# A change to a kernel

A Trainium2 kernel in Tile. Each change is traced through the code before it is run; then its result is given, and at the end why.

## The inputs

From the reference program:

~~~python
D_MODEL = 1024
BATCH = 1
SEQ = 256
DEPTH = 2
DEC_BATCH = 1
DEC_SEQ = 1024
PAST_LEN = 256
GRID_W = 64
N_MIXERS = 2
MIX_WIDTH = D_MODEL
DA_HEADS = 8
DA_DH = 64
DA_DV = 2 * DA_DH
DA_IN = 2 * DA_HEADS * 2 * DA_DH + DA_HEADS * DA_DV + MIX_WIDTH
MLA_HEADS = 8
MLA_Q_LORA = 384
MLA_KV_LORA = 256
MLA_NOPE = 128
MLA_ROPE = 64
MLA_DV = 128
MLA_IN = MLA_Q_LORA + MLA_KV_LORA + MLA_ROPE + MIX_WIDTH
ROPE_THETA = 10000.0
NORM_EPS = 1e-6
Q_BLOCK = 128
kernel_name = 'diffmla_prefix_diffusion_step'
F32 = jnp.float32
_drawn_inputs = setup_inputs
def setup_inputs(seed: int = 0) -> dict:
    key = jax.random.key(seed)
    ks = iter(jax.random.split(key, 32))
    n_diff = (DEPTH + 1) // 2
    n_mla = DEPTH // 2
    def nrm(shape, scale=1.0):
        return jax.random.normal(next(ks), shape, F32) * scale
    def gain(shape):
        return 1.0 + nrm(shape, 0.05)
    return {
        'x_prompt': nrm((BATCH, SEQ, D_MODEL)),
        'x_sample': nrm((DEC_BATCH, DEC_SEQ, D_MODEL)),
        'cache_diff_k': nrm((DEC_BATCH, n_diff, PAST_LEN, DA_HEADS, 2, DA_DH)),
        'cache_diff_v': nrm((DEC_BATCH, n_diff, PAST_LEN, DA_HEADS, DA_DV)),
        'cache_mla_ckv': nrm((DEC_BATCH, n_mla, PAST_LEN, MLA_KV_LORA)),
        'cache_mla_kpe': nrm((DEC_BATCH, n_mla, PAST_LEN, MLA_ROPE)),
        'c': nrm((DEC_BATCH, D_MODEL)),
        'c_ctx': nrm((D_MODEL,)),
        'w_ada': nrm((DEPTH, D_MODEL, 3 * D_MODEL), 0.5 * D_MODEL ** -0.5),
        'b_ada': nrm((DEPTH, 3 * D_MODEL), 0.01),
        'g_pre': gain((DEPTH, D_MODEL)),
        'g_post': gain((DEPTH, D_MODEL)),
        'w_out': nrm((DEPTH, MIX_WIDTH, D_MODEL), MIX_WIDTH ** -0.5),
        'da_w_in': nrm((n_diff, D_MODEL, DA_IN), D_MODEL ** -0.5),
        'da_lam_q1': nrm((n_diff, DA_DH), 0.1),
        'da_lam_k1': nrm((n_diff, DA_DH), 0.1),
        'da_lam_q2': nrm((n_diff, DA_DH), 0.1),
        'da_lam_k2': nrm((n_diff, DA_DH), 0.1),
        'da_g_sub': gain((n_diff, DA_DV)),
        'mla_w_in': nrm((n_mla, D_MODEL, MLA_IN), D_MODEL ** -0.5),
        'mla_g_qa': gain((n_mla, MLA_Q_LORA)),
        'mla_w_qb': nrm((n_mla, MLA_Q_LORA, MLA_HEADS * (MLA_NOPE + MLA_ROPE)), MLA_Q_LORA ** -0.5),
        'mla_g_kva': gain((n_mla, MLA_KV_LORA)),
        'mla_w_kvb': nrm((n_mla, MLA_KV_LORA, MLA_HEADS * (MLA_NOPE + MLA_DV)), MLA_KV_LORA ** -0.5),
    }
def setup_inputs(seed=0):
    import zlib
    import numpy as np
    out = dict(_drawn_inputs(seed))
    spreads = {}
    factors = {'cache_mla_kpe': 3.976,
     'b_ada': 2.78,
     'g_post': 2.84,
     'da_lam_q1': 200.0,
     'da_lam_k1': 2.86,
     'da_lam_q2': 2.905,
     'da_g_sub': 4.059,
     'mla_g_qa': 8.0}
    for name, (base, spread) in spreads.items():
        noise = np.random.default_rng([zlib.crc32(name.encode()), seed]).standard_normal(out[name].shape)
        drawn = base * np.exp(spread * noise) if base else spread * noise
        out[name] = __import__('jax').numpy.asarray(drawn.astype(out[name].dtype))
    for name, factor in factors.items():
        out[name] = (out[name] * factor).astype(out[name].dtype)
    return out
~~~

## The kernel

This version passes the check below. Parts that the changes do not touch are left out, as marked.

~~~python
from contextlib import ExitStack
import concourse.bass as bass
import concourse.tile as tile
from concourse import mybir
from concourse.masks import make_identity
from concourse._compat import with_exitstack
F32 = mybir.dt.float32
F32R = mybir.dt.float32r
BF16 = mybir.dt.bfloat16
AF = mybir.ActivationFunctionType
ALU = mybir.AluOpType
AX = mybir.AxisListType
PSUM = bass.MemoryType.PSUM
DRAM = bass.MemoryType.DRAM
P = 128
D = 1024
KC = 8
H = 8
EPS = 1e-6
NPAIR = 5
CTXP = 4
class Ctx:
    pass
class Feeder:
    def __init__(self, gen):
        self.gen = gen
        self.done = 0.0
    def to(self, ns):
        while self.done < ns:
            v = next(self.gen, None)
            if v is None:
                return
            self.done += v
class Later:
    def __init__(self, every):
        self.every = every
        self.n = 0
        self.queue = []
    def add(self, gen, delay, key=None):
        self.queue.append((self.n + delay, gen, key))
    def tick(self):
        self.n += 1
        if self.n % self.every == 0 and self.queue and self.queue[0][0] <= self.n:
            self.step()
    def step(self):
        if next(self.queue[0][1], self) is self:
            self.queue.pop(0)
            return False
        return True
    def finish(self, key):
        while any(k == key for _, _, k in self.queue):
            self.step()
def drain(gen):
    for _ in gen:
        pass
def f32(ap):
# ... lines 57 to 63 stand in the diff
    QO, QE, KS, VS = (3, 3, 6, 7), (2, 4, 7, 11), (3, 5, 6, 6), (6, 7, 8, 9, 10, 10, 12)
    HD, HE, ND = 44, 3, 12
    HL = (1, 2, 3, 5, 6, 7)
    AC = 215.0
    WARM = 12
    DP, DT = 1, 3
    ORDER = (0, 1, CTXP, 2, 3)
    OUT0, OUT1 = ((0, 1, CTXP), (2, 3)), (tuple(range(NPAIR)),)
    ORD1 = OUT0[0] + OUT0[1]
    FEV, FOD, FX = (0.4, 0.4, 0.6, 1.0, 2.0, 0.4), (0.1, 0.1, 0.2, 0.3, 0.3, 0.1), (0.0, 0.0, 1.0, 1.6, 0.5, 0.6)
    def __init__(self, tc, I, O):
        self.tc = tc
        self.nc = tc.nc
        self.I = I
        self.O = O
        self.n = 0
    def t(self, pool, shape, tag, dt=F32, bufs=None):
        self.n += 1
        kw = {} if bufs is None else {"bufs": bufs}
        return pool.tile(list(shape), dt, tag=tag, name=f"{tag}_{self.n}", **kw)
    @staticmethod
    def x_pair(pr, lat, ctx):
        rows = lat[0, pr * 256:(pr + 1) * 256] if pr < CTXP else ctx[0]
        return rows.rearrange("(t p) n -> p t n", p=P)
    def constants(self, cp, tmp, ps):
        nc, I = self.nc, self.I
        rb = self.t(tmp, [96, P], "rb")
        vecs = [I["c"][0], I["c_ctx"], I["g_pre"][0], I["g_pre"][1], I["g_post"][0], I["g_post"][1]]
        for i, v in enumerate(vecs):
            nc.scalar.dma_start(rb[8 * i:8 * i + 8, :], v.rearrange("(a p) -> a p", p=P))
        nc.scalar.dma_start(rb[48:96, :], I["b_ada"].rearrange("l (a p) -> (l a) p", p=P))
        idt = self.t(tmp, [P, P], "idt")
        make_identity(nc, idt)
        self.identr = self.t(cp, [P, P], "identr", F32R)
        nc.vector.tensor_copy(self.identr, idt)
        self.ident = f32(self.identr)
        self.mhalf = self.t(cp, [P, 2], "mhalf")
        nc.gpsimd.memset(self.mhalf, -0.5)
        pt = self.t(ps, [P, 512], "pj")
        nc.tensor.transpose(pt[:, 0:96], rb, self.ident[:96, :96])
        self.cols = self.t(cp, [P, 12, 8], "cols")
        nc.vector.tensor_copy(self.cols, pt[:, 0:96].rearrange("p (a b) -> p a b", b=8))
        th = self.t(cp, [P, 2, 8], "th")
        nc.scalar.activation(th, self.cols[:, 0:2, :], AF.Tanh, scale=0.5)
        cc = self.t(cp, [P, 2, 8], "cc")
        nc.vector.tensor_scalar(out=cc, in0=self.cols[:, 0:2, :], scalar1=0.5, scalar2=0.0,
                                op0=ALU.mult, op1=ALU.add)
        self.silc = self.t(self.ac, [P, 8, 32], "silc")
        nc.gpsimd.memset(self.silc, 0.0)
        nc.vector.scalar_tensor_tensor(out=self.silc[:, :, 0:2].rearrange("p k c -> p c k"), in0=th, scalar=1.0,
                                       in1=cc, op0=ALU.add, op1=ALU.mult)
        self.sel = self.t(self.ac, [P, 2], "sel")
        nc.vector.reduce_sum(out=self.sel, in_=idt.rearrange("p (j c) -> p c j", j=4)[:, 0:2, :], axis=AX.X)
        self.ada = [self.t(cp, [P, 3, 8, 2], f"ada{l}") for l in range(2)]
    def lam_consts(self, cp, tmp, xp):
        nc, I = self.nc, self.I
        lv = self.t(xp, [P, D], "x", bufs=10)[:, 0:256].rearrange("p (a d) -> p a d", a=4)
        for i, n in enumerate(["da_lam_q1", "da_lam_k1", "da_lam_q2", "da_lam_k2"]):
            nc.sync.dma_start(lv[:, i, :], I[n][0].partition_broadcast(P))
        pr = self.t(tmp, [P, 2, 64], "lampr")
        nc.vector.tensor_tensor(out=pr[:, 0, :], in0=lv[:, 0, :], in1=lv[:, 1, :], op=ALU.mult)
        nc.vector.tensor_tensor(out=pr[:, 1, :], in0=lv[:, 2, :], in1=lv[:, 3, :], op=ALU.mult)
        s = self.t(cp, [P, 2], "lams")
        nc.vector.reduce_sum(out=s, in_=pr, axis=AX.X)
        e = self.t(cp, [P, 2], "lame")
        nc.scalar.activation(e, s, AF.Exp)
        self.neglam = self.t(cp, [P, 1], "neglam")
        nc.vector.scalar_tensor_tensor(out=self.neglam, in0=e[:, 1:2], scalar=-0.2, in1=e[:, 0:1],
                                       op0=ALU.add, op1=ALU.subtract)
        mx = self.t(cp, [P, 1], "lammx")
        nc.vector.reduce_max(out=mx, in_=s, axis=AX.X)
        cl = self.t(cp, [P, 1], "lamcl")
        nc.vector.tensor_scalar(out=cl, in0=mx, scalar1=0.0, scalar2=40.0, op0=ALU.max, op1=ALU.min)
        self.negl = self.t(cp, [P, 2], "negl")
        nc.vector.memset(self.negl[:, 1:2], 0.0)
        nc.vector.tensor_scalar(out=self.negl[:, 0:1], in0=cl, scalar1=-1.0, scalar2=0.0, op0=ALU.mult, op1=ALU.add)
        gs = self.t(tmp, [P, 1], "gsub")
        nc.sync.dma_start(gs, I["da_g_sub"][0].unsqueeze(1))
        self.gsub = self.t(cp, [P, 1], "gsub4")
        nc.vector.tensor_scalar(out=self.gsub, in0=gs, scalar1=0.4, scalar2=0.0, op0=ALU.mult, op1=ALU.add)
    def ada_bias(self, pool):
# ... lines 145 to 147 left out
        for l in range(2):
            nc.vector.tensor_scalar(out=self.bias1[:, 3 * l + 1, :], in0=self.cols[:, 7 + 3 * l, :], scalar1=1.0,
                                    scalar2=1.0, op0=ALU.add, op1=ALU.mult)
# ... lines 151 to 153 left out
    def ada_item(self, l, ch, pj, pool, mtag):
        W = self.I["w_ada"][l].rearrange("(kc p) n -> p kc n", p=P)
        def load():
            ws = [self.t(self.wp, [P, 512], ("wh", "wl")[k % 2]) for k in range(KC)]
# ... lines 158 to 191 left out
    def ada_put(self, l, sec, k0, src):
        nc = self.nc
        n = src.shape[1]
        o = self.ada[l][:, sec, k0:k0 + n, :]
        br = lambda v: v.unsqueeze(2).to_broadcast([P, n, 2])
        nc.vector.tensor_tensor(out=o, in0=src, in1=br(self.bias1[:, 3 * l + sec, k0:k0 + n]), op=ALU.add)
        if sec > 0:
            nc.vector.tensor_tensor(out=o, in0=o, in1=br(self.cols[:, (2 if sec == 1 else 4) + l, k0:k0 + n]),
                                    op=ALU.mult)
    def rstd(self, pool, ss, n, width=1, tag="rs"):
        nc = self.nc
        v = self.t(pool, [P, width], tag + "v")
        nc.vector.tensor_scalar(out=v, in0=ss, scalar1=1.0 / n, scalar2=EPS, op0=ALU.mult, op1=ALU.add)
# ... lines 205 to 207 left out
    def norm_pair(self, xs, pool, sp):
        nc = self.nc
        n = len(xs[0])
        ss = self.t(sp, [P, n, 2], "ss")
        for i, pieces in enumerate(xs):
            for j, x in enumerate(pieces):
                nc.scalar.activation(self.t(pool, [P, D], "junk", BF16)[:, 0:x.shape[1]], x, AF.Square,
                                     accum_out=ss[:, j, i:i + 1])
        if n == 2:
            nc.vector.tensor_tensor(out=ss[:, 0, :], in0=ss[:, 0, :], in1=ss[:, 1, :], op=ALU.add)
        r = self.rstd(sp, ss[:, 0, :], D, 2)
        for i, pieces in enumerate(xs):
            for x in pieces:
                nc.vector.tensor_scalar(out=x, in0=x, scalar1=r[:, i:i + 1], scalar2=None, op0=ALU.mult)
# ... lines 222 to 227 left out
    def norm_pair_to_hT(self, xs, l, pair, big, pool, ps, pstag):
# ... lines 229 to 231 left out
        for kk in range(0, KC, 2):
            pt = self.t(ps, [P, 2, 256], pstag)
            for j in range(2):
                for i, pieces in enumerate(xs):
                    x, o = (pieces[0], 0) if len(pieces) == 1 or kk < 6 else (pieces[1], 6)
                    nc.tensor.transpose(pt[:, j, i * P:(i + 1) * P], x[:, (kk + j - o) * P:(kk + j - o + 1) * P],
                                        self.ident)
            for j in range(2):
                k = kk + j
# ... lines 241 to 243 left out
                nc.scalar.activation(full, pt[:, j, :], AF.Identity, scale=a, bias=s)
                nc.vector.tensor_copy(hh[:, k, :], full)
                nc.vector.tensor_tensor(out=hl[:, k, :], in0=full, in1=f32(hh[:, k, :]), op=ALU.subtract)
            yield kk
    def weights(self, W, cols, kb=2, ks=None):
        nc, wp = self.nc, self.wp
# ... lines 250 to 252 left out
        for k0 in range(*(ks or (0, nk)), kb):
            kn = min(kb, nk - k0)
            wh = self.t(wp, [P, kn, tot], "wh", F32R)
            wl = self.t(wp, [P, kn, tot], "wl", F32R)
            st = self.t(wp, [P, kn, tot], "wst", bufs=3)
# ... lines 258 to 261 left out
            nc.scalar.copy(wh, st)
# ... lines 263 to 270 left out
    def rope_inplace(self, pool, x, t0, g, eng, bufs=1):
# ... lines 272 to 277 left out
        eng.tensor_tensor(out=b[:, 0], in0=x2, in1=sin, op=ALU.mult)
        eng.tensor_tensor(out=b[:, 1], in0=x1, in1=sin, op=ALU.mult)
        eng.tensor_tensor(out=x1, in0=x1, in1=cos, op=ALU.mult)
        eng.tensor_tensor(out=x2, in0=x2, in1=cos, op=ALU.mult)
        eng.tensor_tensor(out=x1, in0=x1, in1=b[:, 0], op=ALU.subtract)
        eng.tensor_tensor(out=x2, in0=x2, in1=b[:, 1], op=ALU.add)
    def weights_x(self, W, cols):
        nc, wp = self.nc, self.wp
        nk = W.shape[1]
        out = []
        for k0 in range(0, nk, 2):
            kn = min(2, nk - k0)
            wh = self.t(wp, [P, 2, kn, P], "wh", F32R)
            wl = self.t(wp, [P, 2, kn, P], "wl", F32R)
            st = self.t(wp, [P, kn, 256], "wst", bufs=3)
# ... lines 293 to 298 left out
            nc.scalar.copy(vh, sv)
# ... lines 300 to 305 left out
    def l0_qk_item(self, kind, hp):
# ... lines 307 to 309 left out
        def put(src, x, t0, n, copy):
            hi = self.t(c.rp, [P, 512], "hi", F32R, bufs=4)[:, 0:n]
            lo = self.t(c.rp, [P, 512], "lo", F32R, bufs=4)[:, 0:n]
            copy(hi, src)
            nc.vector.tensor_tensor(out=lo, in0=src, in1=f32(hi), op=ALU.subtract)
            for j, v in ((0, hi), (1, lo)):
                nc.sync.dma_start(dst[2 * j + x][:, t0:t0 + n], f32(v))
        def turn(raw, t0):
# ... lines 318 to 321 left out
            for x in range(2):
                put(pt[:, x].rearrange("p t k -> p (t k)"), x, t0, 256, nc.scalar.copy)
        def gen(ws):
            if kind == "k":
                cr = self.t(c.stg, [P, 2, 256], "s")
                nc.sync.dma_start(cr, I["cache_diff_k"][0, 0, :, 2 * hp:2 * hp + 2].rearrange(
                    "(t p) h c d -> p t (h c d)", p=P))
                halves = self.t(c.stg, [P, 2, 256], "s")
# ... lines 330 to 332 left out
            for tg in range(2):
                hh, hl = self.hG[tg]
                r = []
                for x in range(2):
# ... lines 337 to 345 left out
                    nc.scalar.copy(r[x], ps)
# ... lines 347 to 350 left out
                for x in range(2):
                    nc.vector.tensor_tensor(out=m[x], in0=r[x], in1=sin, op=ALU.mult)
                    nc.vector.tensor_tensor(out=r[x], in0=r[x], in1=cos, op=ALU.mult)
# ... lines 354 to 375 left out
            if kind == "k":
                mixed, raw = (self.t(c.stg, [P, 2, 256], "s") for _ in range(2))
                nc.scalar.copy(mixed, ps)
# ... lines 379 to 385 left out
            else:
                for x in range(2):
                    put(ps[:, x, :], x, 1024, 256, nc.scalar.copy)
                yield 360
        return lambda: self.weights_x(W, [((0 if kind == "q" else 1024) + hp * 256, 256)]), gen
    def l0_tok_item(self, kind, hp, each=None):
        nc, I, c = self.nc, self.I, self.c
        W = I["da_w_in"][0].rearrange("(kc p) n -> p kc n", p=P)
        def gen(ws):
            for pr in range(NPAIR):
# ... lines 396 to 409 left out
                else:
                    g = self.t(c.stg, [P, 2, 256], "s")
                    nc.scalar.activation(g, ps, AF.Tanh, scale=0.5)
                    nc.vector.scalar_tensor_tensor(out=g, in0=g, scalar=1.0, in1=ps, op0=ALU.add, op1=ALU.mult)
                    nc.sync.dma_start(self.gdram[pr].rearrange("(t p) n -> p t n", p=P)[:, :, hp * 256:(hp + 1) * 256],
# ... lines 415 to 421 left out
    def l0_split_v(self, hp, src, slot):
        nc, c = self.nc, self.c
        hi, lo = (self.t(c.stg, [P, 2, 256], "s", F32R) for _ in range(2))
        nc.scalar.copy(hi, src)
        nc.vector.tensor_tensor(out=lo, in0=src, in1=f32(hi), op=ALU.subtract)
        for o, v in zip(self.vd[hp], (hi, lo)):
            nc.sync.dma_start(o[:, slot:slot + 2, :], f32(v))
    def l0_cached_v(self, hp):
        cr = self.t(self.c.stg, [P, 2, 256], "s")
# ... lines 431 to 433 left out
    def l0_put_v(self, hp, pr, ps):
        nc = self.nc
        self.l0_split_v(hp, ps, 2 * pr if pr < CTXP else 10)
        if pr == CTXP:
            raw = self.t(self.c.stg, [P, 2, 256], "s")
            nc.scalar.copy(raw, ps)
# ... lines 440 to 457 left out
    def l0_load_v(self, h):
# ... lines 459 to 461 left out
        for t, src in zip(v, self.vd[h // 2]):
            nc.sync.dma_start(f32(t), src[:, :, o:o + P])
        return v
    def l0_load_q(self, h, pr):
# ... lines 466 to 468 left out
        for o in range(2):
            for b in range(4):
                src = self.qsd[h // 2][b ^ 2 * o][r:r + 64, pr * 256:(pr + 1) * 256]
                nc.sync.dma_start(f32(q)[32 * b:32 * b + 32, :, o, :], src.rearrange("(c d) t -> d c t", c=2))
        return q
    def l0_scores(self, u, q, ks):
        nc, c = self.nc, self.c
        kl = ks
        if u.pr == CTXP:
# ... lines 478 to 489 left out
            nc.vector.scalar_tensor_tensor(out=bias.rearrange("p (i c) -> p i c", i=2),
                                           in0=m.rearrange("p (i c) -> p i c", i=2), scalar=-0.125,
                                           in1=self.negl.unsqueeze(1).to_broadcast([P, 2, 2]),
                                           op0=ALU.mult, op1=ALU.add)
            e = self.t(c.ep, [P, 1280], "e")
            for j in range(4):
                nc.scalar.activation(e[:, j * 256:(j + 1) * 256], S[:, j, :], AF.Exp, bias=bias[:, j:j + 1],
                                     scale=0.125, accum_out=u.Z[:, j:j + 1])
# ... lines 498 to 502 left out
        u.Z = self.t(c.st, [P, 2], "Z")
        mA = self.t(c.st, [P, 2], "mA")
        u.zA = self.t(c.st, [P, 2], "zA")
        st = lambda cc, o: q[:, cc, o, u.i * P:(u.i + 1) * P]
        A = []
        for cc in range(2):
            S = self.t(c.sp, [P, 1024], "S")
            for so in (0, 512):
                for o in range(2):
                    nc.tensor.matmul(S[:, so:so + 512], st(cc, o), kl[cc][:, so:so + 512], start=(o == 0),
                                     stop=(o == 1))
            nc.vector.reduce_max(out=mA[:, cc:cc + 1], in_=S, axis=AX.X)
            A.append(S)
            yield
        mid = self.t(c.pj, [P, 2, 256], "pj")
        for cc in range(2):
            for o in range(2):
                nc.tensor.matmul(mid[:, cc, :], st(cc, o), kl[cc][:, 1024:1280], start=(o == 0), stop=(o == 1))
        nc.vector.reduce_max(out=m, in_=mid, axis=AX.X)
        nc.vector.tensor_tensor(out=m, in0=m, in1=mA, op=ALU.max)
        nc.vector.scalar_tensor_tensor(out=bias, in0=m, scalar=-0.125, in1=self.negl, op0=ALU.mult, op1=ALU.add)
        u.es = [self.t(c.ep, [P, 1280], "e") for _ in range(2)]
        for cc in range(2):
            nc.scalar.activation(u.es[cc][:, 0:1024], A[cc], AF.Exp, bias=bias[:, cc:cc + 1], scale=0.125,
                                 accum_out=u.zA[:, cc:cc + 1])
            nc.scalar.activation(u.es[cc][:, 1024:1280], mid[:, cc, :], AF.Exp, bias=bias[:, cc:cc + 1],
                                 scale=0.125, accum_out=u.Z[:, cc:cc + 1])
        yield
    def l0_weigh(self, u):
        nc, c = self.nc, self.c
        Z = u.Z
        if u.pr == CTXP:
            rz = self.t(c.st, [P, 4], "rzx", bufs=1)
            nc.vector.reciprocal(rz, Z)
            cf = self.t(c.st, [P, 2], "cfx", bufs=1)
            nc.vector.scalar_tensor_tensor(out=cf, in0=Z[:, 0:4:2], scalar=self.neglam, in1=rz[:, 1:4:2],
                                           op0=ALU.mult, op1=ALU.mult)
            for i in range(2):
                w = u.es[:, (2 * i + 1) * 256:(2 * i + 2) * 256]
                nc.vector.scalar_tensor_tensor(out=w, in0=w, scalar=cf[:, i:i + 1],
                                               in1=u.es[:, 2 * i * 256:(2 * i + 1) * 256], op0=ALU.mult, op1=ALU.add)
            u.rz = [rz[:, 0:1], rz[:, 2:3]]
            return
        nc.vector.tensor_tensor(out=Z, in0=Z, in1=u.zA, op=ALU.add)
        rz = self.t(c.st, [P, 2], "rz", bufs=6)
        nc.vector.reciprocal(rz, Z)
        cf = self.t(c.st, [P, 1], "cf")
        nc.vector.scalar_tensor_tensor(out=cf, in0=Z[:, 0:1], scalar=self.neglam, in1=rz[:, 1:2],
                                       op0=ALU.mult, op1=ALU.mult)
        e0, w = u.es
        for c0, cn in u.groups:
            sl = slice(c0 * P, (c0 + cn) * P)
            nc.vector.scalar_tensor_tensor(out=w[:, sl], in0=w[:, sl], scalar=cf, in1=e0[:, sl],
                                           op0=ALU.mult, op1=ALU.add)
        u.rz = [rz[:, 0:1]]
        u.e = w
    def l0_turn_ctx(self, u):
        nc, c = self.nc, self.c
        u.pth, u.ptl = ([self.t(c.pt, [P, 2, 256], f"pt{x}2", F32R)] for x in "hl")
        tp = self.t(c.tp, [P, 2, 256], "pj")
        for i in range(2):
            for j in range(2):
                o = (2 * i + 1) * 256 + j * P
                nc.tensor.transpose(tp[:, j, i * P:(i + 1) * P], u.es[:, o:o + P], self.ident)
        nc.scalar.copy(u.pth[0], tp)
        nc.vector.tensor_tensor(out=u.ptl[0], in0=tp, in1=f32(u.pth[0]), op=ALU.subtract)
    def p_transpose(self, u):
        nc, c = self.nc, self.c
        for g, (c0, cn) in enumerate(u.groups):
            tp = self.t(c.tp, [P, 4, P], c.ttag)
            for j in range(cn):
                nc.tensor.transpose(tp[:, j, :], u.e[:, (c0 + j) * P:(c0 + j + 1) * P], self.ident)
            hi = u.pth[g][:, 0:cn, u.i * P:(u.i + 1) * P]
            nc.scalar.copy(hi, tp[:, 0:cn, :])
            nc.vector.tensor_tensor(out=u.ptl[g][:, 0:cn, u.i * P:(u.i + 1) * P], in0=tp[:, 0:cn, :], in1=f32(hi),
                                    op=ALU.subtract)
            yield
    def l0_values(self, u, rz, vh, vl, feed):
        nc, c = self.nc, self.c
        h, pr = u.h, u.pr
# ... lines 583 to 588 stand in the diff
            self.mm3(pv[:, 0:256], (vh[:, vs, :], vl[:, vs, :]), (u.pth[g][:, j, :], u.ptl[g][:, j, :]),
                     ch == 0, ch == nch - 1)
        oT = self.t(c.st, [P, 256], "oT", bufs=1)
        nc.scalar.copy(oT, pv[:, 0:256])
        feed()
        for i in range(2):
# ... lines 595 to 609 stand in the diff
        for h in range(H):
            for pr in range(NPAIR):
                nch = 10 if pr < CTXP else 2
                groups = [(g, min(4, nch - g)) for g in range(0, nch, 4)]
                for i in range(2):
                    u = Ctx()
                    u.h, u.pr, u.i, u.groups = h, pr, i, groups
                    units.append(u)
        return units
    def l0_units(self):
        units = []
        for h in range(H):
            for pr in self.ORDER:
                for i in range(2 if pr < CTXP else 1):
                    u = Ctx()
                    u.h, u.pr, u.i, u.groups = h, pr, i, [(0, 4), (4, 4), (8, 2)]
                    u.first = len(units) % 9 == 0
                    units.append(u)
        return units
    def pt_tiles(self, u, prev):
        c = self.c
        if u.i == 0:
            u.pth = [self.t(c.pt, [P, 4 if i < 2 else 2, 256], f"pth{i}", F32R) for i in range(len(u.groups))]
            u.ptl = [self.t(c.pt, [P, 4 if i < 2 else 2, 256], f"ptl{i}", F32R) for i in range(len(u.groups))]
        else:
            u.pth, u.ptl = prev.pth, prev.ptl
# ... lines 636 to 651 stand in the diff
        if pr not in self.yT:
            self.yT[pr] = self.big_pair(self.yG, pr)
        hh, hl = self.yT[pr]
        pt = self.t(c.pj, [P, 2, 256], "pj")
        for j in range(2):
            for i in range(2):
                nc.tensor.transpose(pt[:, j, i * P:(i + 1) * P], y[:, i, j * P:(j + 1) * P], self.ident)
        nc.scalar.activation(hh[:, 2 * kk:2 * kk + 2, :], pt, AF.Copy, scale=self.gsub)
        nc.vector.scalar_tensor_tensor(out=hl[:, 2 * kk:2 * kk + 2, :], in0=pt, scalar=self.gsub,
                                       in1=f32(hh[:, 2 * kk:2 * kk + 2, :]), op0=ALU.mult, op1=ALU.subtract)
        yield 440
    def gate_y_item(self, hp, more):
        self.gated = -1
        def each(pr):
# ... lines 666 to 672 stand in the diff
                    if 0 <= n - j < len(gs):
                        next(gs[n - j], None)
                return 440 if n >= 2 else 0
            n = cnt = 0
            for v in self.chain([(lambda: ws, gate)] + more):
                cnt += 1
                while n < len(at) and cnt >= at[n]:
                    v += step(n)
                    n += 1
                yield v
            for n in range(n, len(gs) + 2):
                yield step(n)
        return load, gen
    def l0_items(self):
        c = self.c
        self.yT, self.yG, self.rest = {}, {}, []
        mods = [(0, 4), (0, 5)] + [(1, j) for j in range(6)]
        def item(x):
            k, j = x[0], int(x[1])
            if k in "qk":
                return self.l0_qk_item(k, j), 32 * 693 + 16 * 360 + (880 if k == "k" else 0)
            if k == "a":
                return self.ada_item(*mods[j], lambda: c.pj, lambda: c.stg, "s"), KC * self.AC + 600
            if k == "y":
                more = [item(f"a{n}") for n in self.YA]
                return self.gate_y_item(j, [it for it, _ in more]), 80 * 360 + 15 * 440 + sum(t for _, t in more)
            return self.l0_tok_item(k, j), 80 * 360
        return [item(x) for x in (self.P1 + " " + self.P2).split()]
    def l0_heads(self, items):
        c = self.c
        n1 = len(self.P1.split())
        T1, T2 = (sum(t for _, t in w) for w in (items[:n1], items[n1:]))
        feeder = Feeder(self.chain([it for it, _ in items]))
        feeder.to(T1 - 1)
        units = self.l0_units()
        qs = {}
        ks, vs = {0: self.l0_load_k(0)}, {}
        def load_q(n):
            if n < len(units) and units[n].i == 0:
                u = units[n]
                qs[u.h, u.pr] = self.l0_load_q(u.h, u.pr)
        for n in range(3):
            load_q(n)
        vs[0] = self.l0_load_v(0)
        yield
        def scores(n):
            if n >= len(units):
                return iter(())
            u = units[n]
            return self.l0_scores(u, qs[u.h, u.pr], ks[u.h])
        base, acc, total = T1, [0.0], [T2]
        weight = 4 * sum(self.FEV) + 4 * sum(self.FOD) + sum(self.FX)
        def feed(w):
            acc[0] += w
            feeder.to(base + min(1.0, acc[0] / (8 * weight)) * total[0])
        feeder.to(base + 2000)
        drain(scores(0))
        feeder.to(base + 8000)
        drain(scores(1))
        self.l0_weigh(units[0])
        feeder.to(base + 12000)
        base, total[0] = base + 12000, T2 - 12000
        post, yc, ylist = iter(()), None, [0, 1, 2, CTXP, 3]
        for n, u in enumerate(units):
            h, j = u.h, n % 9
            f = self.FX if u.pr == CTXP else self.FOD if u.i else self.FEV
            if yc:
                next(yc)
            if j == 0 and h:
                vs[h] = self.l0_load_v(h)
            if j == 2 and h + 1 < H:
                ks[h + 1] = self.l0_load_k(h + 1)
            load_q(n + 3)
            sc = scores(n + 2)
            if u.pr < CTXP:
                self.pt_tiles(u, units[n - 1])
                turns = self.p_transpose(u)
                next(sc, None)
                for w in f[:2]:
                    next(turns)
# ... lines 753 to 767 left out
            if u.i or u.pr == CTXP:
                rz = u.rz * 1 if u.pr == CTXP else units[n - 1].rz + u.rz
                post = self.l0_values(u, rz, *vs[h], lambda: feed(f[4]))
# ... lines 771 to 776 left out
            if h == H - 1 and j >= 6 and ylist[0] < CTXP and self.gated >= min(CTXP, ylist[0] // 2 * 2 + 1):
                if ylist[0] < 2 or j == 8:
                    yc = self.y_chunk(ylist.pop(0), 3)
# ... lines 780 to 786 left out
    def gp_rows(self, out, l, cond, ps, pstag):
        nc = self.nc
        for half in range(2):
# ... lines 790 to 793 left out
            pv = pt.rearrange("p a b -> p (a b)")
            for o, a, b in ([(out[0][:, 0:512], 0, 512)] if half == 0 else
                            [(out[0][:, 512:768], 0, 256), (out[1], 256, 512)]):
                nc.scalar.copy(o, pv[:, a:b])
# ... lines 798 to 801 left out
    def out_items(self, l, groups, yT, zp, pool, sp, pj, gps, after):
# ... lines 803 to 805 left out
        def item(n, prs):
            def gen(ws):
                for pr in prs:
# ... lines 809 to 812 left out
                    ss = sss[pr]
                    yh, yl = yT[pr]
                    for tiles in [(0,), (1,)] if l and n == 3 and pr == NPAIR - 1 else [(0, 1)]:
# ... lines 816 to 821 left out
                        for i in tiles:
                            nc.scalar.activation(self.t(pool, [P, D], "junk", BF16)[:, 0:256], ps[:, i, :], AF.Square,
                                                 accum_out=ss[:, n, i:i + 1])
                        zn = zs[pr][:, :, n * 256:(n + 1) * 256] if n < 3 else None
                        if n < 3 and gp is None:
                            nc.scalar.copy(zn, ps)
                        elif n < 3:
                            nc.vector.tensor_tensor(
                                out=zn, in0=ps, op=ALU.mult,
                                in1=gp[0][:, n * 256:(n + 1) * 256].unsqueeze(1).to_broadcast([P, 2, 256]))
                        if n == 2:
                            for j in (1, 2):
                                nc.vector.tensor_tensor(out=ss[:, 0, :], in0=ss[:, 0, :], in1=ss[:, j, :], op=ALU.add)
                            nc.vector.tensor_scalar(out=ss[:, 0, :], in0=ss[:, 0, :], scalar1=1.0 / D,
                                                    scalar2=EPS, op0=ALU.mult, op1=ALU.add)
                        after(n, pr, tiles, (zs[pr], ps, ss, gp))
# ... lines 838 to 841 left out
    def residual(self, zz, tiles, x0, xt, gp, pool, sp):
        nc = self.nc
        z, ps, ss, scaled = zz
        lo, hi = tiles[0], tiles[-1] + 1
        v = self.t(sp, [P, 2], "rsv")[:, 0:hi - lo]
        nc.vector.scalar_tensor_tensor(out=v, in0=ss[:, 3, lo:hi], scalar=1.0 / D, in1=ss[:, 0, lo:hi],
                                       op0=ALU.mult, op1=ALU.add)
        r = self.t(sp, [P, 2], "rs")[:, 0:hi - lo]
        nc.gpsimd.tensor_tensor(out=r, in0=v, in1=self.mhalf[:, 0:hi - lo], op=ALU.pow)
        for i in tiles:
            ri = r[:, i - lo:i - lo + 1]
            tmp = self.t(pool, [P, 256], "ztmp")
            nc.vector.scalar_tensor_tensor(out=tmp, in0=ps[:, i, :], scalar=ri, in1=gp[1],
                                           op0=ALU.mult, op1=ALU.mult)
            nc.vector.tensor_tensor(out=xt[:, i, :], in0=xt[:, i, :], in1=tmp, op=ALU.add)
            if scaled is None:
                nc.vector.scalar_tensor_tensor(out=z[:, i, :], in0=z[:, i, :], scalar=ri, in1=gp[0],
                                               op0=ALU.mult, op1=ALU.mult)
                nc.vector.tensor_tensor(out=z[:, i, :], in0=z[:, i, :], in1=x0[i], op=ALU.add)
            else:
                nc.vector.scalar_tensor_tensor(out=z[:, i, :], in0=z[:, i, :], scalar=ri, in1=x0[i],
                                               op0=ALU.mult, op1=ALU.add)
# ... lines 864 to 880 left out
    def split_T(self, ps, pstag, srcs, out, nb):
        nc = self.nc
        for b0 in range(0, nb, 2):
            bn = min(2, nb - b0)
            pt = self.t(ps, [P, 2, 256], pstag)
            for b in range(bn):
                for i, src in enumerate(srcs):
                    nc.tensor.transpose(pt[:, b, i * P:(i + 1) * P], src[:, (b0 + b) * P:(b0 + b + 1) * P], self.ident)
            hi = out[:, 0, b0:b0 + bn, :]
            nc.scalar.copy(hi, pt[:, 0:bn, :])
            nc.vector.tensor_tensor(out=out[:, 1, b0:b0 + bn, :], in0=pt[:, 0:bn, :], in1=f32(hi), op=ALU.subtract)
            yield
    def row_norm(self, x, n, grow, sp, pool, tag, w):
        nc = self.nc
        ss = self.t(sp, [P, 1], "ss")
        junk = self.t(pool, [P, w], tag, BF16)
        nc.scalar.activation(junk[:, 0:n], x, AF.Square, accum_out=ss)
        r = self.rstd(sp, ss, n)
        nc.vector.scalar_tensor_tensor(out=x, in0=x, scalar=r, in1=grow, op0=ALU.mult, op1=ALU.mult)
    def l1_items(self, c1, c2, later, switch):
# ... lines 901 to 906 left out
        def ev_kva(pr, ps):
            raw = self.t(c1.pool, [P, 2, 256], "kva", bufs=2)
            nc.scalar.copy(raw, ps)
# ... lines 910 to 918 left out
        def second():
            m.qaT = [self.t(c2.mp, [P, 2, 3, 256], f"qaT{p}", F32R) for p in range(NPAIR)]
            c2.gq = self.t(c2.pool, [P, 384], "gq")
            nc.sync.dma_start(c2.gq, I["mla_g_qa"][0].partition_broadcast(P))
            c2.qa = [self.t(c2.pool, [P, 2, 384], f"qa{p}") for p in range(NPAIR)]
        def kp_split(kpe, slot):
# ... lines 925 to 927 left out
            def store():
# ... lines 929 to 933 left out
                nc.scalar.copy(m.kpA[:, slot * P:(slot + 2) * P], pt[:, 0, :])
# ... lines 935 to 937 left out
        def ev_q2(pr, ps):
# ... lines 939 to 941 left out
            nc.scalar.copy(c2.qa[pr][:, :, 256:384], ps[:, :, 0:128])
# ... lines 943 to 953 left out
        def ev_q1(pr, ps):
            qa = c2.qa[pr]
            nc.scalar.copy(qa[:, :, 0:256], ps)
# ... lines 957 to 960 left out
        def gate_item(h):
            def gen(ws):
                yield None
                for s in range(0, NPAIR, 2):
                    n = min(2, NPAIR - s)
# ... lines 966 to 974 left out
                    nc.scalar.activation(g, ps[:, 0:n, :], AF.Tanh, scale=0.5)
                    nc.scalar.activation(gh, ps[:, 0:n, :], AF.Copy, scale=0.5)
                    nc.vector.scalar_tensor_tensor(out=g, in0=g, scalar=1.0, in1=gh, op0=ALU.add, op1=ALU.mult)
# ... lines 978 to 981 left out
        def qpe_item(g):
            def gen(ws):
# ... lines 984 to 986 left out
                def table(pr):
                    rt = self.t(self.wp, [P, 2, 256], "wst", bufs=3)
                    nc.sync.dma_start(rt, I["ropeT"][:, :, pr * 256:(pr + 1) * 256])
                    return rt
                for pr in range(NPAIR):
# ... lines 992 to 1003 left out
                    if pr < CTXP:
# ... lines 1005 to 1007 left out
                        nc.scalar.copy(r, ps)
                        nc.vector.tensor_tensor(out=t, in0=r, in1=sin, op=ALU.mult)
                        nc.vector.tensor_tensor(out=r, in0=r, in1=cos, op=ALU.mult)
                        nc.vector.tensor_tensor(out=r[:, 0, :], in0=r[:, 0, :], in1=t[:, 1, :], op=ALU.subtract)
                        nc.vector.tensor_tensor(out=r[:, 1, :], in0=r[:, 1, :], in1=t[:, 0, :], op=ALU.add)
                    nc.scalar.copy(hi, r)
# ... lines 1014 to 1028 left out
    def l1_kn(self, h, out):
# ... lines 1030 to 1036 left out
        for s in range(0, 6, 2):
# ... lines 1038 to 1042 left out
            for o, a, b in ([(kl[:, :, s * 256:(s + 2) * 256], 0, 2)] if s < 4 else
                            [(kl[:, :, 1024:1280], 0, 1), (kx, 1, 2)]):
                src = ps[:, a:b, :].rearrange("p a b -> p (a b)")
                nc.scalar.copy(o[:, 0, :], src)
                nc.vector.tensor_tensor(out=o[:, 1, :], in0=src, in1=f32(o[:, 0, :]), op=ALU.subtract)
            yield 1310
    def l1_qn(self, h, out):
# ... lines 1050 to 1054 left out
        for s in range(0, NPAIR, 2):
            ps = self.l1_ps("q")
            for j in range(min(2, NPAIR - s)):
# ... lines 1058 to 1060 left out
            for j in range(min(2, NPAIR - s)):
                q = self.t(c.qn, [P, 2, 256], f"qn{s + j}", F32R)
                nc.scalar.copy(q[:, 0, :], ps[:, j, :])
# ... lines 1064 to 1066 left out
    def l1_v(self, h, out):
# ... lines 1068 to 1074 left out
        for s in range(6):
# ... lines 1076 to 1082 left out
            nc.scalar.copy(hi, ps)
# ... lines 1084 to 1091 left out
    def l1_scores(self, u, kn, qn, qpe):
# ... lines 1093 to 1104 left out
        Z = self.t(c.st, [P, 2], "Z")
# ... lines 1106 to 1122 left out
        nc.vector.tensor_scalar(out=bias, in0=m1, scalar1=-sc, scalar2=0.0, op0=ALU.mult, op1=ALU.add)
        if lat:
            nc.scalar.activation(e[:, 0:nm], S, AF.Exp, bias=bias, scale=sc, accum_out=Z[:, 0:1])
        nc.scalar.activation(e[:, nm:nk], mid, AF.Exp, bias=bias, scale=sc, accum_out=Z[:, 1:2])
# ... lines 1127 to 1129 left out
        rz = self.t(c.st, [P, 1], "rz")
        nc.vector.reciprocal(rz, z1)
        nc.vector.tensor_scalar(out=e[:, 0:nk], in0=e[:, 0:nk], scalar1=rz, scalar2=None, op0=ALU.mult)
        u.e = e
    def l1_values(self, u, vh, vl):
        nc, c = self.nc, self.c
        h, pr = u.h, u.pr
# ... lines 1137 to 1140 left out
        pv = self.t(c.tp, [P, 512], "tp")
        for ch in range(nch):
            g, j = ch // 4, ch % 4
            vs = ch if lat else 10 + ch
            self.mm3(pv[:, 0:256], (vh[:, vs, h % 2, :], vl[:, vs, h % 2, :]), (u.pth[g][:, j, :], u.ptl[g][:, j, :]),
                     ch == 0, ch == nch - 1)
        y = self.t(c.st, [P, 256], "yT", bufs=1)
        nc.vector.tensor_tensor(out=y, in0=pv[:, 0:256], in1=gT, op=ALU.mult)
# ... lines 1149 to 1217 left out
    def yT_load(self, pr, h0, h1):
        nc = self.nc
        hi, lo = self.yT[pr]
        for h in range(h0, h1):
            st = self.t(self.ysp, [P, 256], "yst")
            nc.sync.dma_start(st, self.yTd[h][pr])
            nc.scalar.copy(hi[:, h, :], st)
            nc.vector.tensor_tensor(out=lo[:, h, :], in0=st, in1=f32(hi[:, h, :]), op=ALU.subtract)
    def run(self, ctx):
# ... lines 1227 to 1232 left out
        self.ydram = [self.t(dp, [256, D], f"y{p}") for p in range(NPAIR)]
        self.gdram = [self.t(dp, [256, D], f"g{p}") for p in range(NPAIR)]
        self.x1d = [[self.t(dp, [P, 2, n], f"x1_{n}_{p}") for n in (768, 256)] for p in range(NPAIR)]
        self.gTd = [[self.t(dp, [P, 256], f"gTd{h}_{p}") for p in range(NPAIR)] for h in range(H)]
        self.qpd = [[self.t(dp, [P, 1280], f"qpd{g}_{b}") for b in range(4)] for g in range(2)]
        self.yTd = [[self.t(dp, [P, 256], f"yTd{h}_{p}") for p in range(NPAIR)] for h in range(H)]
        self.wp = pool(ctx, "w", 5)
# ... lines 1240 to 1247 left out
        with ExitStack() as s1:
            c.stg = pool(s1, "stg", 4)
# ... lines 1250 to 1267 left out
            def early(pr):
                pieces = [[x] for x in xs[pr]]
                self.norm_pair(pieces, xp, sp)
                hgen[pr] = self.norm_pair_to_hT(pieces, 0, pr, big, xp, ps, "xt")
# ... lines 1272 to 1314 left out
            with tc.manual_schedule(engines={mybir.EngineType.PE}):
                m = ada_sums(0)
                idle = self.t(ps, [P, 512], "xt")
# ... lines 1318 to 1377 left out
        def load_x(pr):
            x0 = [self.t(yp, [P, 768], "x0", bufs=3) for _ in range(2)]
            xt = self.t(yp, [P, 2, 256], "xt", bufs=3)
# ... lines 1381 to 1383 left out
            nc.sync.dma_start(xt, x[:, :, 768:1024])
            x0s[pr] = x0, xt
        def x_pair(pr, zz, gp):
            x0, xt = x0s.pop(pr)
            self.residual(zz, (0, 1), x0, xt, gp, yp, sp)
            for o, src in zip(self.x1d[pr], (zz[0], xt)):
                nc.sync.dma_start(o, src)
            xs[pr] = [[zz[0][:, i, :], xt[:, i, :]] for i in range(2)]
# ... lines 1392 to 1394 left out
        def turn(pr):
            norms.finish(pr)
            yield from self.norm_pair_to_hT(xs.pop(pr), 1, pr, big, yp, ps, "xt")
# ... lines 1398 to 1402 left out
        def after(n, pr, tiles, zz):
            i = self.ORD1.index(pr)
            if n == 0 and i < len(self.ylate):
                y = self.y_chunk(self.ylate[i], 3, yp)
                next(y)
                later.add(y, 4, ("y", self.ylate[i]))
            if n == 0 and i + 1 < NPAIR:
                later.finish(("y", self.ORD1[i + 1]))
            if n == 3:
                gp = gps[0]
                if pr == CTXP:
                    gp = self.t(yp, [P, 768], "x0", bufs=3), self.t(yp, [P, 2, 256], "xt", bufs=3)[:, 0, :]
                    self.gp_rows(gp, 0, 1, ps, "xt")
# ... lines 1416 to 1420 left out
        gps = {0: self.gp_rows(self.gp_tile(zp, 0), 0, 0, ps, "xt")}
# ... lines 1422 to 1461 left out
        with ExitStack() as s1:
# ... lines 1463 to 1471 left out
            gps = {j: self.gp_rows(self.gp_tile(zp, j), 1, j, ps, "xt") for j in range(2)}
            x1 = {}
            def after_out(n, pr, tiles, zz):
                if n == 0:
                    x1[pr] = [self.t(yp, [P, 2, w], f"x1_{w}_{pr}") for w in (768, 256)]
                    for x, src in zip(x1[pr], self.x1d[pr]):
                        nc.sync.dma_start(x, src)
                if n < 3:
                    return
                x0, xt = x1[pr]
                self.residual(zz, tiles, [x0[:, i, :] for i in range(2)], xt, zz[3], yp, sp)
                o = self.x_pair(pr, self.O["xl"], self.O["xc"])[:, tiles[0]:tiles[-1] + 1, :]
                sl = slice(tiles[0], tiles[-1] + 1)
                nc.sync.dma_start(o[:, :, 768:1024], xt[:, sl, :])
# ... lines 1486 to 1531 left out
~~~

## The check

Each version is built for the chip and then run in the instruction-level simulator with its race detector on. The run must end, and the outputs must be finite and agree with the reference within bounds. A version can fail by a data race, a semaphore race, a deadlock, NaN or inf, wrong values, a read of memory that it has not written, or a refusal by the build. The simulator fills memory that was never written with NaN and refuses most reads of bytes that still belong to an earlier tile. Tile gives a tile its slot at its first write; tiles of one tag take their slots in the order in which the code first writes them, while other ready work may be reordered; a deadlock over slots is found when the kernel is built.

## Change 1, to the kernel above

~~~diff
--- before.py
+++ after.py
@@ -57,7 +57,7 @@
     return ap.bitcast(F32)
 class K:
     P1 = "k0 q0 k1 q1 k2 q2 k3 q3"
-    P2 = "v1 a0 a1 v2 g0 a2 v3 a3 g1 a4 a5 g2 y3"
+    P2 = "v1 g1 v2 g2 a0 v3 g3 a1 a2 a3 a4 a5 y0"
     YA = (6, 7)
     YS = [32 + 4 * n for n in range(6)] + [60 + 2 * n for n in range(6)] + [78 + 3 * n for n in range(5)]
     DA, DB, DC = "kqv", "kqkk", "vvv"
@@ -583,6 +583,9 @@
         lat = pr < CTXP
         nch = 10 if lat else 2
         pv = self.t(c.tp, [P, 512], "pj")
+        if h > 1:
+            gt = self.t(c.stg, [P, 2, P], "s")
+            nc.sync.dma_start(gt, self.gdram[pr].rearrange("(t p) n -> p t n", p=P)[:, :, h * P:(h + 1) * P])
         for ch in range(nch):
             g, j = ch // 4, ch % 4
             vs = ch if lat else 10 + ch
@@ -595,15 +598,20 @@
             nc.tensor.transpose(pv[:, 256 + i * P:256 + (i + 1) * P], oT[:, i * P:(i + 1) * P], self.ident)
         y = self.t(c.st, [P, 2, P], "y", bufs=1)
         ss = self.t(c.st, [P, 2], "oss")
-        nc.scalar.copy(y, pv[:, 256:512].rearrange("p (t d) -> p t d", t=2))
+        for i in range(2):
+            nc.scalar.activation(y[:, i, :], pv[:, 256 + i * P:256 + (i + 1) * P], AF.Copy, scale=rz[i])
         yield
         for i in range(2):
             nc.scalar.activation(oT[:, i * P:(i + 1) * P], y[:, i, :], AF.Square,
-                                 scale=rz[i], accum_out=ss[:, i:i + 1])
+                                 accum_out=ss[:, i:i + 1])
         r = self.rstd(c.st, ss, P, 2, tag="ors")
         for i in range(2):
-            nc.vector.tensor_scalar(out=y[:, i, :], in0=y[:, i, :], scalar1=r[:, i:i + 1], scalar2=rz[i],
-                                    op0=ALU.mult, op1=ALU.mult)
+            if h > 1:
+                nc.vector.scalar_tensor_tensor(out=y[:, i, :], in0=y[:, i, :], scalar=r[:, i:i + 1], in1=gt[:, i, :],
+                                               op0=ALU.mult, op1=ALU.mult)
+            else:
+                nc.vector.tensor_scalar(out=y[:, i, :], in0=y[:, i, :], scalar1=r[:, i:i + 1], scalar2=None,
+                                        op0=ALU.mult)
         nc.sync.dma_start(self.ydram[pr].rearrange("(t p) n -> p t n", p=P)[:, :, h * P:(h + 1) * P], y)
     def units(self):
         units = []
@@ -636,16 +644,18 @@
     def y_chunk(self, pr, kk, late=None, alt=False):
         nc, c = self.nc, self.c
         if late:
-            y, g = (self.t(late, [P, 2, 256], "xt", bufs=3) for j in range(2))
+            y, g = self.t(late, [P, 2, 256], "xt", bufs=3), None
         elif alt:
-            y, g = (self.t(self.wp, [P, 2, 256], "wst", bufs=3) for j in range(2))
+            y = self.t(self.wp, [P, 2, 256], "wst", bufs=3)
+            g = None if kk else self.t(self.wp, [P, 2, 256], "wst", bufs=3)
         else:
             yg = self.t(c.kst, [P, 2, 2, 256], "kl", bufs=4)
             y, g = yg[:, 0], yg[:, 1]
-        for o, src in ((y, self.ydram), (g, self.gdram)):
+        for o, src in ((y, self.ydram), (g, self.gdram))[:1 if kk else 2]:
             nc.sync.dma_start(o, src[pr].rearrange("(t p) n -> p t n", p=P)[:, :, kk * 256:(kk + 1) * 256])
         yield 1
-        nc.vector.tensor_tensor(out=y, in0=y, in1=g, op=ALU.mult)
+        if kk == 0:
+            nc.vector.tensor_tensor(out=y, in0=y, in1=g, op=ALU.mult)
         yield 1
         if late:
             yield 1
@@ -666,7 +676,7 @@
             self.gated = pr
         load, gate = self.l0_tok_item("g", hp, each)
         def gen(ws):
-            gs = [self.y_chunk(pr, kk, alt=(3 * pr + kk) % 2) for pr in range(NPAIR) for kk in range(3)]
+            gs = [self.y_chunk(pr, kk, alt=(3 * pr + (kk + 2) % 3) % 2) for pr in range(NPAIR) for kk in (1, 2, 0)]
             at = self.YS
             def step(n):
                 for j in range(3):
~~~

### Trace

1. The hunks in order.
 - P2: the item order becomes v1 g1 v2 g2 a0 v3 g3 a1 a2 a3 a4 a5 y0. Gate 0 is now produced in the last item instead of gate 3.
 - l0_values, first part: for h > 1 a tile gt [P,2,128] of `c.stg` tag "s" is loaded from gdram columns h*128.
 - l0_values, second part: the PSUM evacuation becomes two Copy activations with scale rz[i]; Square loses its scale; the final multiply uses r and gt for h > 1, and r alone otherwise.
 - y_chunk: gate load and gate multiply remain only for kk == 0.
 - gate_y_item: kk runs 1, 2, 0 with a changed alt formula.

2. Is the gate mathematics the same? Before, y = pv*r*rz, then y*g in y_chunk for all kk. Chunk kk covers columns kk*256, which are heads 2kk and 2kk+1. Now heads 0 and 1 stay ungated in ydram and kk = 0 multiplies them; heads 2 to 7 are gated in l0_values and kk = 1, 2, 3 do not multiply. Every column is gated exactly once. Square previously summed (y*rz)^2; now y already holds pv*rz, so ss is the same and r*y equals the old r*rz*pv. `gsub` is applied per partition after the transpose and commutes with the gate.

3. Who writes gdram columns 256 to 1023 before l0_values reads them in code order? Tile orders a read after a write only if the write is traced first, so the feeder positions decide. Costs: v and g 28800 each, a 8*215+600 = 2320, y0 28800+6600+4640 = 40040. T2 = 6*28800+6*2320+40040 = 226760. After the 12000 lead, each head advances (226760-12000)/8 = 26845. In P2 time: v1 ends 28800, g1 57600, v2 86400, g2 115200, a0 117520, v3 146320, g3 175120.

4. Head 2 starts at 12000+53690 = 65690, after 57600. Head 4 starts at 119380, after 115200. Head 6 starts at 173070, before g3 ends at 175120. Does head 6 read too early? A g item visits pr 0 to 4 at 5760 each: g3 has pr 0 at 152080, pr 1 at 157840, pr 2 at 163600, pr 3 at 169360, pr 4 (CTXP) at 175120. Only CTXP is late relative to the head's start. ORDER puts CTXP at j = 4. The weights are FEV 4.8, FOD 1.1, FX 4.1, total 4*4.8+4*1.1+4.1 = 27.7. Units j = 0 to 3 advance 11.8/27.7*26845, about 11436, giving about 184500. l0_values for CTXP is created in unit j = 4, so its gate has been written with about 9400 to spare. The exact store position inside l0_tok_item is in left-out lines, but one pair's group is 5760, under this slack.

5. Do the v items still meet their loads? `vs[h] = self.l0_load_v(h)` at j = 0 needs v1 at 65690 (ends 28800), v2 at 119380 (ends 86400), v3 at 173070 (ends 146320). All precede.

6. Gate 0 is now consumed inside its own item. `at` = 32,36,40,44,48,52, then 60,62,...,70, then 78,81,84,87,90. The kk = 0 chunks sit at indices 2, 5, 8, 11, 14, so they load at cnt 40, 52, 64, 70, 84. With 80 yields over 5 pairs the gate stores fall around 16, 32, 48, 64, 80. The tightest are 70 against 64 and 84 against 80. At cnt 84 the gate generator is exhausted and the count comes from the chained ada item, so pair 4 is stored. The order (1, 2, 0) gives that room; with kk = 0 first, index 12 at 78 would have preceded the store.

7. Is ydram written for those chunks? y0 starts at 186720, and cnt 32 is near 198240, which is (198240-12000)/26845 = 6.94 heads. The chunks need heads up to 5. The kk = 3 chunks are issued under the same j and `gated` conditions as before and need no gate 0.

8. alt: (kk+2)%3 maps 1, 2, 0 to 0, 1, 2, so alt is index%2 as before. Alternate chunks with kk = 0 take two "wst" tiles of three, the others one, which never exceeds the earlier use. For kk != 0 the second half of the "kl" tile is neither written nor read. The slice `[:1 if kk else 2]` parses as an end bound and drops the (None, gdram) pair. Late chunks are always kk = 3, so g = None is never touched.

9. Slot pressure on "s" (`c.stg = pool(s1, "stg", 4)`). gt lives from before mm3, across one yield, to the final multiply, while feed() emits item code. Can later "s" tiles wait on gt, with gt's reader behind them? A v item holds at most cr, hi and lo, or hi/lo and then raw; a g item holds one g. Three plus gt is four. hi and lo are released by their own stores, which precede further requests. gt needs [P,2,128], within the [P,2,256] slot, so the pool does not grow. The ada item's holding of "s" is in left-out lines; a short evacuation is all its printed cost suggests. Only one l0_values generator is held in `post`, so two gts would need it to be replaced unfinished, and the advancing lines are left out.

10. Operand legality. `AF.Copy` with a [P,1] scale from PSUM is already used with `scale=self.gsub`. The Trainium skill's ScalarE page allows a per-partition scale pointer. rz[i] is [P,1] for the tokens of tile i, and after the transpose partitions are tokens. y, r and gt in scalar_tensor_tensor are SBUF tiles from partition 0, so the quadrant rule for two SBUF inputs is met. rz is now read earlier than before, which shortens its six-slot life.

11. Are races opened? gt's load, the gdram stores, ydram and y all go through Tile tiles, so their semaphores are generated. The two Copy reads of pv are on ScalarE after the TensorE transposes, with pv still alive. a0 to a5 move, but chunks (0,4), (0,5) and layer 1 feed code after the heads.

12. Weighing: the riskiest new access is gt's read of gdram[CTXP] for head 6, closed by ORDER placing CTXP at j = 4, position 184500 against 175120. Next comes the kk = 0 load at cnt 84 against 80, closed by `for kk in (1, 2, 0)`. Slot pressure on "s" remains a small residue. The forecast is that the version passes.

Verdict before the run: it passes the check (chance of passing: 87 in 100).

### Result

The version passed the check. It also gave the right result on a Trainium2 chip.

## Why change 1 passed

A near version was refused by the build:

~~~text
ValueError: Not enough space for pool "st" with 4.90625 kb per partition, max_allocated=0 in MemoryType.SB. There was 3 kb per partition left
  Pool allocated at kernel.py:1239
  line 1539, in kernel: kernel_body(tc, ins, outs)
~~~

From that version to this one:

~~~diff
--- before.py
+++ after.py
@@ -585,5 +585,5 @@
         pv = self.t(c.tp, [P, 512], "pj")
         if h > 1:
-            gt = self.t(c.st, [P, 2, P], "gv")
+            gt = self.t(c.stg, [P, 2, P], "s")
             nc.sync.dma_start(gt, self.gdram[pr].rearrange("(t p) n -> p t n", p=P)[:, :, h * P:(h + 1) * P])
         for ch in range(nch):
@@ -677,5 +677,5 @@
         load, gate = self.l0_tok_item("g", hp, each)
         def gen(ws):
-            gs = [self.y_chunk(pr, kk, alt=(3 * pr + kk) % 2) for pr in range(NPAIR) for kk in range(3)]
+            gs = [self.y_chunk(pr, kk, alt=(3 * pr + (kk + 2) % 3) % 2) for pr in range(NPAIR) for kk in (1, 2, 0)]
             at = self.YS
             def step(n):
~~~

The easiest place to break was room for the new gate tile. `gt = self.t(c.stg, [P, 2, P], "s")` holds 2*128*4 = 1024 bytes per buffer and shares tag "s", whose printed tiles are already [P, 2, 256], 2048 bytes, so nothing grows.

The near version wrote `self.t(c.st, [P, 2, P], "gv")`, a new tag in pool "st". The build then needed 4.90625 KiB with 3 KiB left. The line that makes the pool is not printed, but two buffers (2 KiB) leave 2.90625 KiB, which fits. One would leave 3.90625, and three would leave 1.90625, less than the 2 KiB of `oT` and `y`. The rule comes from the message, and from the pool rule that tiles of one tag share slots of the largest size.

The second differing line guards order. A read of `gdram` is ordered after a write only if the write is traced first. With kk running 1, 2, 0 the last gate load is at count 84, after the 80 gate steps. In the near order it is at 78, probably before the last pair's store; not run.

Heads 6 and 7 read what g3 wrote. It ends at 175120, and the first CTXP read, at `ORDER` position j = 4, falls in a unit that starts near 184700.

The trace in hindsight. The forecast was right. Step 9 decided the space point with "so the pool does not grow"; step 6 decided the gate order, and its counts 40, 52, 64, 70, 84 recount correctly. Step 4 is false in "FX 4.1, total 4*4.8+4*1.1+4.1 = 27.7": FX sums to 3.7 and the total is 27.3, so the position at which unit j = 4 starts is 12000+6*26845+11.8/27.3*26845, about 184673, and the spare there about 9550, not 9400. The conclusion stands. The store position in step 4, and the ada holding and the advance of `post` in step 9, rested on left-out lines; the pass settles the slot doubt and the order of the gate reads for this schedule.

To carry over. When a change adds a tile, check whether its tag is new in its pool and multiply by the buffers. When it moves a DRAM read into interleaved generators, count that the write is traced before it, down to the last pair.
